# A change to a kernel

A Trainium2 kernel in raw Bass. Each change is traced through the code before it is run; then its result is given, and at the end why.

## The inputs

From the reference program:

~~~python
D_MODEL = 2048
BATCH = 1
SEQ = 256
DEPTH = 1
PLE_DIM = 256
ATTN_HEADS = 16
ATTN_KV_HEADS = 4
ATTN_HEAD_DIM = 64
ATTN_GROUP = ATTN_HEADS // ATTN_KV_HEADS
ATTN_Q_WIDTH = ATTN_HEADS * ATTN_HEAD_DIM
ATTN_KV_WIDTH = ATTN_KV_HEADS * ATTN_HEAD_DIM
WINDOW = 128
ATTN_BLOCK = 128
ROPE_THETA = 10000.0
HGRN_WIDTH = D_MODEL // 2
HGRN_EXPAND = 128
HGRN_HEADS = HGRN_WIDTH // HGRN_EXPAND
HGRN_DK = HGRN_EXPAND
HGRN_DV = HGRN_WIDTH // HGRN_HEADS
HGRN_CHUNK = 64
D_FF = ((8 * D_MODEL + 3 * 256 - 1) // (3 * 256)) * 256
RMS_EPS = 1e-6
IN_SIZES = (ATTN_Q_WIDTH, ATTN_KV_WIDTH, ATTN_KV_WIDTH,
            HGRN_HEADS * HGRN_DK, HGRN_HEADS * HGRN_DK, HGRN_HEADS * HGRN_DV, HGRN_HEADS * HGRN_DV,
            D_MODEL, D_MODEL)
IN_WIDTH = sum(IN_SIZES)
DEPTH_2 = 2
D_FOURIER = D_MODEL // 2
FOURIER_GROUPS = 8
FOURIER_GROUP_DIM = D_FOURIER // FOURIER_GROUPS
V_HEAD_DIM = 128
D_ATTN = D_MODEL // 2
N_HEADS = D_ATTN // V_HEAD_DIM
QK_NOPE_DIM = 128
def setup_inputs(seed=0):
    out = dict(first_inputs(seed))
    for name, value in second_inputs(seed + 1).items():
        if name != "x":
            out[name + "_2"] = value
    return out
def setup_inputs(seed=0):
    import zlib
    import numpy as np
    out = dict(_drawn_inputs(seed))
    spreads = {}
    factors = {'attn_sinks': 3.077,
     'hgrn_gnorm': 3.795,
     'g_mix_post': 3.887,
     'g_ffn_pre': 3.934,
     'g_ffn_post': 5.387,
     'g_ple_pre': 8.0,
     'g_ple_post': 5.672,
     'b_ada_2': 8.0,
     'q_norm_2': 8.0,
     'w_q_b_2': 4.884,
     'kv_norm_2': 8.0}
    for name, (base, spread) in spreads.items():
        noise = np.random.default_rng([zlib.crc32(name.encode()), seed]).standard_normal(out[name].shape)
        drawn = base * np.exp(spread * noise) if base else spread * noise
        out[name] = __import__('jax').numpy.asarray(drawn.astype(out[name].dtype))
    for name, factor in factors.items():
        out[name] = (out[name] * factor).astype(out[name].dtype)
    return out
~~~

## The kernel

This version passes the check below. Parts that the changes do not touch are left out, as marked.

~~~python
from contextlib import ExitStack
from collections import deque
import numpy as np
import concourse.bass as bass
from concourse import mybir
F32 = mybir.dt.float32
F32R = mybir.dt.float32r
I32 = mybir.dt.int32
ALU = mybir.AluOpType
ACTF = mybir.ActivationFunctionType
AX = mybir.AxisListType
P = 128
D = 2048
DFF = 5632
NRAW = 4
NSPL = 4
LEAD = 3
SLACK = 4.0
EPS = 1e-6
MAGIC = 12582912.0
ALPHA = 4.0 ** 0.25
TWO_PI = 2.0 * np.pi
# ... lines 23 to 26 left out
LEVELS = (64, 32, 16, 8, 4, 2, 1)
K_ID, K_U, K_ONE, K_AM, K_HM = 0, 128, 256, 384, 640
K_IF = K_HM + 64 * len(LEVELS)
K_MH = K_IF + 32
K_N = K_MH + 4
# ... lines 32 to 49 left out
    cs = np.concatenate([np.cos(ang) * sc, np.sin(ang) * sc], axis=1).astype(np.float32)
# ... lines 51 to 93 left out
FPARTS = ((0, 4), (4, 8), (8, 11))
# ... lines 95 to 109 left out
def program(nc, A, out, stop=None):
    es = ExitStack()
    with es:
        def sb(name, shape, dt=F32):
            return es.enter_context(nc.sbuf_tensor(name, shape, dt))
        def sem(name):
            return es.enter_context(nc.semaphore(name))
        CST = sb("cst", [P, K_N])
        COLS = sb("cols", [P, 80])
        BCOL = sb("bcol", [P, 96])
        MOD = sb("mod", [P, 96])
        ROPE = sb("rope", [P, 2, 2, 2, 32])
        ST = sb("st", [P, 256])
        RAW = sb("raw", [P, NRAW, 1024])
        WH = sb("wh", [P, NSPL, 1024], F32R)
        WL = sb("wl", [P, NSPL, 1024], F32R)
        HH = sb("hh", [P, 16, 256], F32R)
        HL = sb("hl", [P, 16, 256], F32R)
        AH = sb("ah", [P, 16, 256], F32R)
        AL = sb("al", [P, 16, 256], F32R)
        AR = sb("arena", [P, 88 * 256])
        BANK = [es.enter_context(nc.psum_tensor(f"bank{i}", [P, 512], F32)) for i in range(8)]
# ... lines 132 to 135 left out
        def flatten(ws):
            o = []
            for w in ws:
                if isinstance(w, list):
                    o += flatten(w)
                elif w is not None:
                    o.append(w)
            return o
        clock = dict.fromkeys(("pe", "act", "dve", "pool", "sp", "dma"), 0.0)
        at_ = {}
        def size(ap):
            n = 1
            for d in ap.shape[1:]:
                n *= d
            return n
        def put(eng, f, waits, sig=True, cost=0.1):
            flat = flatten(waits)
            end = max([clock[eng]] + [at_[w] + 0.1 for w in flat if w in at_]) + cost
            clock[eng] = end
            tok = None
            if sig:
                count[eng] += 1
                tok = (esem[eng], count[eng])
                at_[tok] = end + 0.15
            queue[eng].append((f, flat, esem[eng] if sig else None, 1))
            return tok
        def dma(eng, dst, src, s, waits):
            flat = flatten(waits)
            if s not in dsem:
                dsem[s] = [sem(f"d_{s}"), 0]
            dsem[s][1] += 16
            queue[eng].append((lambda e: e.dma_start(dst, src), flat, dsem[s][0], 16))
            clock["dma"] = max([clock["dma"]] + [at_[w] for w in flat if w in at_]) + size(dst) * 4 * dst.shape[0] / 360e3
            tok = (dsem[s][0], dsem[s][1])
            at_[tok] = clock["dma"] + 2.0
            return tok
        def now():
            return [(esem[n], count[n]) for n in esem if count[n]]
        def vcost(eng, ap):
            return 0.1 + size(ap) * (0.0025 if eng == "pool" else 0.00105)
        def mm(o, l, r, start, stop_, *w, sig=False, skip=False):
            return put("pe", lambda e: e.matmul(o, l, r, start=start, stop=stop_, skip_group_check=skip), w, sig,
                       size(r) / 2400.0 * (4 if r.dtype == F32 else 1) + 0.003)
        IDN = CST[:, K_ID:K_ID + P]
        ONES = CST[:, K_ONE:K_ONE + P]
        def tr(o, i, *w, sig=False, idn=None):
            idn = IDN if idn is None else idn
            return put("pe", lambda e: e.transpose(o, i, idn), w, sig, 0.12)
        def act(o, i, f, *w, scale=1.0, bias=None, accum=None):
            def g(e):
                k = {}
                if bias is not None:
                    k["bias"] = bias
                if accum is not None:
                    k["accum_out"] = accum
                return e.activation(o, i, f, scale=scale, **k)
            return put("act", g, w, cost=0.2 + size(o) / 1250.0)
        def tt(o, a, b, op, *w, eng="dve"):
            return put(eng, lambda e: e.tensor_tensor(o, a, b, op), w, cost=vcost(eng, o))
        def ts(o, a, s1, s2, op0, op1, *w, eng="dve"):
            if op1 is None:
                return put(eng, lambda e: e.tensor_scalar(o, a, s1, None, op0), w, cost=vcost(eng, o))
            return put(eng, lambda e: e.tensor_scalar(o, a, s1, s2, op0, op1), w, cost=vcost(eng, o))
        def stt(o, a, s, b, op0, op1, *w):
            return put("dve", lambda e: e.scalar_tensor_tensor(out=o, in0=a, scalar=s, in1=b, op0=op0, op1=op1), w,
                       cost=vcost("dve", o))
        def cp(o, i, *w, eng="dve"):
            if eng == "act":
                return act(o, i, ACTF.Copy, *w)
            return put(eng, lambda e: e.tensor_copy(o, i), w, cost=vcost(eng, o))
        def red(o, i, op, *w, negate=False):
            return put("dve", lambda e: e.tensor_reduce(o, i, AX.X, op, negate=negate), w, cost=vcost("dve", i))
        def kb(off, size):
            return AR[:, off * 256:(off + size) * 256]
        st_at = [0]
        def stat(n):
            o = st_at[0]
            if o + n > 256:
                o = 0
            st_at[0] = o + n
            return ST[:, o:o + n]
# ... lines 217 to 232 left out
            def _(e):
                run(e, "sp")
                if "out" in dsem:
                    e.wait_ge(dsem["out"][0], dsem["out"][1])
            @blk.gpsimd
            def _(e):
                run(e, "pool")
            @blk.scalar
            def _(e):
                run(e, "act")
            @blk.vector
            def _(e):
                run(e, "dve")
            @blk.tensor
            def _(e):
                run(e, "pe")
# ... lines 249 to 251 left out
        def give(n, tok):
            bank_rel[n] = [tok]
            free.append(n)
        chain = deque()
        sides = []
        def step(g):
            try:
                next(g)
                return True
            except StopIteration:
                return False
        force = [False]
        def ready(*toks):
            while not force[0] and any(at_.get(t, 0) > clock["pe"] for t in flatten(toks)):
                yield
        def banks(n, *toks):
            yield from ready(*toks)
            while len(free) < n:
                yield
            return [free.popleft() for _ in range(n)]
        def emitted():
            return sum(len(q) for q in queue.values())
# ... lines 274 to 286 left out
        def until(cond):
            n = 0
            while not cond():
                force[0] = n > 0
                step_all()
                n += 1
                assert n < 5000, "stuck"
            force[0] = False
        def idle():
            until(lambda: not chain and not sides)
        CS = kb(48, 4).rearrange("p (k n) -> p k n", k=2)
        CC = kb(52, 1)
        WF = kb(53, 4).rearrange("p (g n) -> p g n", g=8)
        AB = kb(80, 8).rearrange("p (s g n) -> p s g n", s=2, g=8)
        def prefetch(l, rel):
            dma("pool", CS, A["k_cs"].rearrange("(k p) n -> p k n", p=P), "fc", [rel])
            dma("pool", CC, A["k_cc"], "fc", [rel])
            t_c = dma("pool", WF, A["w_fmix_2"][l].rearrange("g c d -> c g d"), "fc", [rel])
            tk = {"c": t_c}
            def mixes():
                for s in range(2):
                    for g in (0, 4):
                        (bk,) = yield from banks(1, t_c)
                        t = mm(BANK[bk][:, :], CC[:, s * P:(s + 1) * P], WF[:, g:g + 4, :].rearrange("p g n -> p (g n)"),
                               True, True, t_c, bank_rel[bk], sig=True)
                        yield
                        t = cp(AB[:, s, g:g + 4, :].rearrange("p g n -> p (g n)"), BANK[bk][:, :], t, rel, eng="act")
                        give(bk, t)
                tk["ab"] = t
            sides.append(mixes())
            return tk
        class Split:
            def __init__(self, hi, lo):
                self.hi, self.lo = hi, lo
                self.tok = [None] * 16
                self.read = [None] * 16
        H, Y = Split(HH, HL), Split(AH, AL)
# ... lines 324 to 326 left out
        STG = kb(2, 1)[0:16, 0:128]
        t_stg = dma("sp", STG, A["g_mix_pre"].rearrange("a (r c) -> (a r) c", c=P), "stg", [])
        t_x = [dma("sp", X0[:, :, 0:512], xd[:, :, 0:512], "x0", [])]
        STK, STB = kb(0, 1)[:, 0:128], kb(0, 1)[:, 128:256]
# ... lines 331 to 338 left out
        NSTK = at
        t_stk = dma("pool", STB[0:96, :], A["b_ada_2"].rearrange("a (r c) -> (a r) c", c=P), "stk", [])
        POSI, POSF = kb(1, 1)[0:4, 0:128].bitcast(I32), kb(1, 1)[0:4, 128:256]
# ... lines 342 to 344 left out
        POS = ST[:, 248:252]
        LBR = kb(32, 8).rearrange("p (a n) -> p a n", a=2)
# ... lines 347 to 349 left out
        SINK = ST[:, 232:248]
        t_sink = dma("pool", SINK, A["attn_sinks"].partition_broadcast(P).rearrange("p a n -> p (a n)"), "lb", [])
        GN = ST[:, 96:224]
# ... lines 353 to 355 left out
        def stat(n):
            o = st_at[0]
            if o + n > st_lim:
                o = 0
            st_at[0] = o + n
            return ST[:, o:o + n]
        WORK = {}
# ... lines 363 to 375 left out
        ADA = [kb(80, 4), kb(84, 4)]
# ... lines 377 to 434 left out
        CCOL = COLS[:, 48:64]
        def block(name, operand, kts, evac, *args):
            nm, wn, row0, nk, n0, nw = blocks[bi[0]]
            assert nm == name and nk == len(kts), (nm, name, nk)
            a = bi[0] % 2
            bi[0] += 1
            until(lambda: acc_free[a] is not None)
            rel, acc_free[a] = acc_free[a], None
            acc = (BANK[2 * a], BANK[2 * a + 1])
            t = None
            for u in range(0, nk, 2):
                kk = min(2, nk - u)
                g = gu[0]
                lim = where[min(g + LEAD, len(where) - 1)]
                while ptr[0] <= lim:
                    take_item()
                for q in range(kk):
                    kt = kts[u + q]
                    until(lambda: operand.tok[kt] is not None)
                    s = g % NSPL
                    wh = WH[:, s, q * nw:(q + 1) * nw]
                    wl = WL[:, s, q * nw:(q + 1) * nw]
                    for m in range(2):
                        o = acc[m][:, 0:nw]
                        hi = operand.hi[:, kt, m * P:(m + 1) * P]
                        lo = operand.lo[:, kt, m * P:(m + 1) * P]
                        f = u + q == 0
                        e = u + q == nk - 1
                        mm(o, hi, wh, f, False, operand.tok[kt], split_tok[g], rel if f else None)
                        mm(o, hi, wl, False, False)
                        t = mm(o, lo, wh, False, e, sig=(q == kk - 1 and m == 1))
                unit_tok.append(t)
                for q in range(kk):
                    operand.read[kts[u + q]] = t
                gu[0] += 1
                step_all()
            def done(tok):
                acc_free[a] = [tok]
            (sides if name == "pproj" else chain).append(evac(acc, t, done, *args))
        def tr_split(nat, toks, dst, kts, scale=None, bias=None, tmp=None, tmp_rel=None, res=None):
            if not isinstance(toks, list):
                toks = [toks]
            parts = []
            for k0 in range(0, len(kts), 2):
                kk = kts[k0:k0 + 2]
                if not parts:
                    (bk,) = yield from banks(1, toks)
                elif free:
                    (bk,) = yield from banks(1)
                else:
                    for z in parts:
                        put_split(*z)
                    parts = []
                    (bk,) = yield from banks(1)
                b = BANK[bk]
                for q in range(len(kk)):
                    for m in range(2):
                        f = q == 0 and m == 0
                        t = tr(b[:, q * 256 + m * P:q * 256 + (m + 1) * P],
                               nat[:, m, (k0 + q) * P:(k0 + q + 1) * P],
                               toks if f else None, bank_rel[bk] if f else None,
                               sig=(q == len(kk) - 1 and m == 1))
                if res is not None:
                    res["pe"] = t
                parts.append((bk, t, dst, kk, k0, scale, bias, tmp, tmp_rel))
            yield
            for z in parts:
                put_split(*z)
            yield
        def put_split(bk, t, dst, kk, k0, scale, bias, tmp, tmp_rel):
            wr = [dst.read[k] for k in kk]
            n = len(kk)
            assert kk == list(range(kk[0], kk[0] + n))
            hi, lo = dst.hi[:, kk[0]:kk[0] + n, :], dst.lo[:, kk[0]:kk[0] + n, :]
            ps = BANK[bk][:, 0:n * 256].rearrange("p (k t) -> p k t", k=n)
            if bias is not None:
                T = tmp[(k0 // 2) % 2]
                for q in range(n):
                    t = ts(T[:, q * 256:(q + 1) * 256], ps[:, q, :], scale[k0 + q], bias[k0 + q],
                           ALU.mult, ALU.add, t, tmp_rel.get((k0 // 2) % 2))
                give(bk, t)
                T = T.rearrange("p (k t) -> p k t", k=2)[:, 0:n, :]
                th = act(hi, T, ACTF.Copy, t, wr)
                tl = tt(lo, T, hi.bitcast(F32), ALU.subtract, th, wr)
                tmp_rel[(k0 // 2) % 2] = tl
            elif scale is not None:
                for q in range(n):
                    th = act(hi[:, q, :], ps[:, q, :], ACTF.Copy, t, wr, scale=scale[k0 + q])
                for q in range(n):
                    tl = stt(lo[:, q, :], ps[:, q, :], scale[k0 + q], hi[:, q, :].bitcast(F32),
                             ALU.mult, ALU.subtract, th)
                give(bk, tl)
            else:
                th = act(hi, ps, ACTF.Copy, t, wr)
                tl = tt(lo, ps, hi.bitcast(F32), ALU.subtract, th)
                give(bk, tl)
            for k in kk:
                dst.tok[k] = tl
        BNS = ST[:, 96:144].rearrange("p (m c s) -> p m c s", m=2, c=4)
        def bn_stats(m, c, src, *w):
            return put("dve", lambda e: e.bn_stats(BNS[:, m, c, :], src[:, m, c * 512:(c + 1) * 512]), w,
                       cost=0.6)
        def rstd_of(ss, n, *w):
            m = ss.shape[1]
            s, r = stat(m), stat(m)
            t = red(s, ss, ALU.add, *w)
            t = ts(s, s, 1.0 / n, EPS, ALU.mult, ALU.add, t)
            t = tt(r, s, CST[:, K_MH:K_MH + m], ALU.pow, t, eng="pool")
            return r, t
        JUNK = kb(58, 2)
        junk = {"a": None}
        def square_sum(src, accum, *w):
            n = src.shape[-1]
            o = JUNK[:, 0:n]
            junk["a"] = act(o, src, ACTF.Square, *w, junk["a"], accum=accum)
            return junk["a"]
        t_id = t_cst
        def cols_gen():
            bk = free.popleft()
            tr(BANK[bk][:, 0:NSTK], STK[0:NSTK, :], t_stk, t_id, bank_rel[bk], idn=CST[0:NSTK, K_ID:K_ID + NSTK])
            tr(BANK[bk][:, 128:224], STB[0:96, :], idn=CST[0:96, K_ID:K_ID + 96])
            tp = cp(POSF, POSI, t_pos)
            t = tr(BANK[bk][:, 256:260], POSF, tp, idn=CST[0:4, K_ID:K_ID + 4], sig=True)
            t1 = cp(COLS[:, 0:NSTK], BANK[bk][:, 0:NSTK], t)
            cp(BCOL[:, :], BANK[bk][:, 128:224], t)
            t2 = cp(POS, BANK[bk][:, 256:260], t)
            give(bk, t2)
            t_ccol[0] = act(CCOL, CCOL, ACTF.Silu, t1)
            return t2
        def cols_of(name, l=0):
            o = col[name, l]
            return [COLS[:, o + i:o + i + 1] for i in range(min(16, NSTK - o))]
        GM = ST[:, 0:16]
# ... lines 568 to 574 left out
        for c in range(4):
            if c:
                cs = slice(c * 512, (c + 1) * 512)
                t_x.append(dma("sp", X0[:, :, cs], xd[:, :, cs], f"x{c}", []))
            res = {}
            for _ in tr_split(X0[:, :, c * 512:(c + 1) * 512], [t_x[c], t_gm], H, list(range(4 * c, 4 * c + 4)),
                              scale=[GM[:, 4 * c + i:4 * c + i + 1] for i in range(4)], res=res):
                pass
# ... lines 583 to 587 left out
        SS = ST[:, 224:232].rearrange("p (m c) -> p m c", m=2)
# ... lines 589 to 594 left out
        def x_stats():
            for m in range(2):
                for c in range(4):
                    t = square_sum(X0[:, m, c * 512:(c + 1) * 512], SS[:, m, c:c + 1], t_x[c])
                yield
            x_rd.append(t)
            r, t = rstd_of(SS, D, t)
            t = cp(R1, r, t, t_gm)
            first["r1"] = t
            first["nr1"] = ts(NR1, R1, -1.0, None, ALU.mult, None, t)
        def tables():
# ... lines 606 to 608 left out
            RW = kb(40, 2)
# ... lines 610 to 651 left out
        AQT = kb(56, 8).rearrange("p (b s t) -> p b s t", b=2, s=4)
        AKT = kb(64, 2).rearrange("p (b t) -> p b t", b=2)
        AV = kb(66, 2).rearrange("p (m n) -> p m n", m=2)
        TA = kb(40, 4).rearrange("p (m n) -> p m n", m=2)
        TB = kb(44, 4).rearrange("p (m n) -> p m n", m=2)
        TC = kb(68, 4).rearrange("p (m n) -> p m n", m=2)
# ... lines 658 to 663 left out
            def outv(m):
                def f(a, bb):
                    o = TA[:, m, :].rearrange("p (g k z n) -> p k g z n", g=4, k=2, z=2)
                    a5 = a.rearrange("p (k g) z n -> p k g z n", k=2)
                    b5 = bb.rearrange("p (k g) z n -> p k g z n", k=2)
                    return [(o[:, :, :, z, :], a5[:, :, :, z, :], b5[:, :, :, z, :], op)
                            for z, op in ((0, ALU.subtract), (1, ALU.add))]
                return f
# ... lines 672 to 694 left out
            def outv(m):
                def f(a, bb):
                    o = TA[:, m, 0:256].rearrange("p (h z n) -> p h z n", z=2, n=32)
                    return [(o[:, :, z, :], a[:, :, z, :], bb[:, :, z, :], op)
                            for z, op in ((0, ALU.subtract), (1, ALU.add))]
                return f
# ... lines 701 to 719 left out
        ON = kb(48, 8).rearrange("p (m n) -> p m n", m=2)
        on_tok = {}
        def attention(half):
            S = kb(72 + 8 * half, 4).rearrange("p (h k) -> p h k", h=4)
            PT = kb(76 + 8 * half, 4)
# ... lines 725 to 811 left out
        QT = kb(0, 8).rearrange("p (h t) -> p h t", h=8)
        KT = kb(8, 8).rearrange("p (h t) -> p h t", h=8)
        BT = kb(16, 8).rearrange("p (h t) -> p h t", h=8)
        V = kb(24, 8).rearrange("p (m n) -> p m n", m=2)
        HG = kb(32, 8).rearrange("p (m n) -> p m n", m=2)
# ... lines 817 to 831 left out
        chain.append(lb_gen())
        def tpose(src, toks, dsts, rd, eng, scale=None, rel=None):
            for s0 in (0, 2):
                (bk,) = yield from banks(1, toks)
# ... lines 836 to 886 left out
        def ev_hq(acc, tok, done, b):
            for m in range(2):
                t = act(TA[:, m, :], acc[m][:, :], ACTF.Silu, tok, first["r1"], first["rope"], tfree["A"], scale=R1[:, m:m + 1])
            done(t)
            yield
            rd = {}
            yield from tpose(TA, t, QT[:, 4 * b:4 * b + 4, :], rd, "act", scale=float(128 ** -0.5), rel=stk_read)
            tfree["A"] = [rd["pe"]]
            hg_tok["q", b] = rd["tok"]
        def ev_to(acc, tok, done, dst, func, rr, key, rel):
            for m in range(2):
                t = act(dst(m), acc[m][:, :], func, tok, rel(), scale=rr[:, m:m + 1])
            done(t)
            hg_tok[key] = t
            yield
# ... lines 902 to 913 left out
        def hgrn(b):
            E = kb(64 + 4 * b, 4)
            S = kb(72 + 4 * b, 4).rearrange("p (h m t) -> p h m t", h=4, m=2)
            X = kb(80 + 2 * b, 2).rearrange("p (h t) -> p h t", h=4)
# ... lines 918 to 924 left out
                def cut(z):
                    w = z.rearrange("p h t -> p (h t)").rearrange("p (n z l) -> p n z l", z=2, l=L)
                    return w[:, :, 0, :], w[:, :, 1, :]
# ... lines 928 to 997 left out
            O = E.rearrange("p (m n) -> p m n", m=2)
# ... lines 999 to 1010 left out
            SQ = S.rearrange("p h m t -> p (h m t)")
# ... lines 1012 to 1030 left out
        GA = kb(40, 16).rearrange("p (m n) -> p m n", m=2)
        gb_place = [kb(56, 4), kb(60, 4), kb(0, 4), kb(4, 4)]
        GB = [z.rearrange("p (m n) -> p m n", m=2) for z in gb_place]
# ... lines 1034 to 1037 left out
        for n in range(4):
            if n == 2:
                until(lambda: not sides)
                g_rel[0] = now()
            block("gates", H, list(range(16)), ev_to, lambda m, n=n: GB[n][:, m, :], ACTF.Sigmoid,
                  R1, ("gb", n), lambda: g_rel[0])
# ... lines 1044 to 1047 left out
        XR = kb(64, 16).rearrange("p (m n) -> p m n", m=2)
        ph3 = now()
        t_x2 = [dma("pool", XR[:, m, :], xd[:, m, :], f"xr{m}", [ph3]) for m in range(2)]
        def ev_a(acc, tok, done, n):
            for m in range(2):
                o = GA[:, m, n * 512:(n + 1) * 512]
                t = tt(o, acc[m][:, :], o, ALU.mult, tok, hg_tok["ga", n])
            done(t)
            hg_tok["ma", n] = t
            yield
        def ev_b(acc, tok, done, n):
# ... lines 1059 to 1062 left out
            for m in range(2):
                o = GA[:, m, n * 512:(n + 1) * 512]
                t = tt(o, GB[n][:, m, :], o, ALU.add, t, hg_tok["ma", n], eng="pool")
            yield
            for k in range(4 * n, 4 * n + 4):
                H.tok[k] = None
            yield from tr_split(GA[:, :, n * 512:(n + 1) * 512], t, H, list(range(4 * n, 4 * n + 4)))
            hg_tok["m_rd"] = now()
        if stop is None or stop in ("mix", "ffn", "ple", "l0"):
            for k in range(16):
# ... lines 1073 to 1076 left out
            YR = kb(16, 16).rearrange("p (m n) -> p m n", m=2)
            GR = kb(32, 8)
            row_rel = [ph3]
            y_tok = {}
            def ev_post(acc, tok, done, n, t_row):
                rel = now() if n == 0 else None
                for m in range(2):
                    t1 = square_sum(acc[m][:, :], SS[:, m, n:n + 1], tok, rel)
                    t = tt(YR[:, m, n * 512:(n + 1) * 512], acc[m][:, :], GR[:, n * 512:(n + 1) * 512], ALU.mult,
                           tok, t1, t_row, rel)
                done(t)
                y_tok[n] = [t, t1]
                yield
            def residual(dst, scale, x_tok, nxt):
                while len([k for k in y_tok if isinstance(k, int)]) < 4:
                    yield
                tks = [t for n in range(4) for t in y_tok[n]]
                r, t_r = rstd_of(SS, D, tks)
                def add(n):
                    cs = slice(n * 512, (n + 1) * 512)
                    for m in range(2):
                        t = stt(XR[:, m, cs], YR[:, m, cs], r[:, m:m + 1], XR[:, m, cs], ALU.mult, ALU.add,
                                t_r, tks, x_tok)
                    nxt[n] = t
                    if scale is None:
                        for m in range(2):
                            nxt["bn"] = bn_stats(m, n, XR, t)
                add(0)
                for n in range(4):
                    if n < 3:
                        add(n + 1)
                    if scale is not None:
                        yield from tr_split(XR[:, :, n * 512:(n + 1) * 512], nxt[n], dst,
                                            list(range(4 * n, 4 * n + 4)), scale=scale[4 * n:4 * n + 4])
                y_tok.clear()
                nxt["y_rd"] = now()
                if scale is None:
                    return
                for m in range(2):
                    for n in range(4):
                        t = square_sum(XR[:, m, n * 512:(n + 1) * 512], SS[:, m, n:n + 1], nxt[n], t_r)
                r2, t = rstd_of(SS, D, t)
                nxt["r"] = cp(R1, r2, t, nxt["y_rd"])
            def row_load(name, l, place, key, rel):
                return dma("pool", place, A[name][l:l + 1, :].partition_broadcast(P).rearrange("p a n -> p (a n)"),
                           key, [rel])
            def clear(op):
                for k in range(16):
                    op.tok[k] = None
            t_row = row_load("g_mix_post", 0, GR, "row", ph3)
            for n in range(4):
                block("wo", H, list(range(16)), ev_post, n, t_row)
            clear(Y)
            nx = {}
            chain.append(residual(Y, cols_of("g_ffn_pre"), t_x2, nx))
            until(lambda: "r" in nx)
            if stop == "mix":
                idle()
                return finish()
        if stop is None or stop in ("ffn", "ple", "l0"):
            G_ = [kb(0, 4).rearrange("p (m n) -> p m n", m=2), kb(4, 4).rearrange("p (m n) -> p m n", m=2)]
            U_ = [kb(8, 4).rearrange("p (m n) -> p m n", m=2), kb(12, 4).rearrange("p (m n) -> p m n", m=2)]
            E_ = kb(40, 16).rearrange("p (m n) -> p m n", m=2)
# ... lines 1140 to 1142 left out
            def ev_gate(acc, tok, done, c):
                for m in range(2):
                    t = act(G_[c % 2][:, m, :], acc[m][:, :], ACTF.Silu, tok, g_free[c % 2], frel,
                            scale=R1[:, m:m + 1])
                gk[c] = t
                done(t)
                yield
            def ev_up(acc, tok, done, c, kt0):
                for m in range(2):
                    t = stt(U_[c % 2][:, m, :], acc[m][:, :], R1[:, m:m + 1], G_[c % 2][:, m, :], ALU.mult,
                            ALU.mult, tok, gk[c], u_free[c % 2], frel)
                done(t)
                g_free[c % 2] = [t]
                yield
                res = {}
                yield from tr_split(U_[c % 2], t, H, list(range(kt0, kt0 + 4)), res=res)
                u_free[c % 2] = [res["pe"]]
            t_row = row_load("g_ffn_post", 0, GR, "row", nx["y_rd"])
            ya = {}
            def ev_down(acc, tok, done, n, part, t_row):
                cs = slice(n * 512, (n + 1) * 512)
                if part == 0:
                    for m in range(2):
                        t = cp(YR[:, m, cs], acc[m][:, :], tok, frel, eng="act")
                elif part == 1:
                    for m in range(2):
                        t = tt(YR[:, m, cs], acc[m][:, :], YR[:, m, cs], ALU.add, tok, ya[n])
                else:
                    for m in range(2):
                        t = tt(YR[:, m, cs], acc[m][:, :], YR[:, m, cs], ALU.add, tok, ya[n])
                    done(t)
                    yield
                    for m in range(2):
                        t = square_sum(YR[:, m, cs], SS[:, m, n:n + 1], t)
                    for m in range(2):
                        t1 = tt(YR[:, m, cs], YR[:, m, cs], GR[:, cs], ALU.mult, t, t_row, eng="pool")
                    y_tok[n] = [t, t1]
                    return
                ya[n] = t
                done(t)
                yield
            for part, (p0, p1) in enumerate(FPARTS):
# ... lines 1185 to 1189 left out
                if part == 2:
                    PN = kb(56, 2).rearrange("p (m n) -> p m n", m=2)
                    t_p = dma("pool", PN, A["p"][0, 0].rearrange("(m p) n -> p m n", p=P), "pn", [frel])
                    clear_k = [14, 15]
                    for k in clear_k:
                        H.tok[k] = None
                    chain.append(tr_split(PN, t_p, H, clear_k))
                for n in range(4):
                    block("down", H, list(range(4 * (p1 - p0))), ev_down, n, part, t_row)
            clear(Y)
            nx = {}
# ... lines 1201 to 1205 left out
            def ev_p(acc, tok, done, n):
                for m in range(2):
                    t = cp(E_[:, m, n * 512:(n + 1) * 512], acc[m][:, :], tok, eng="act")
                e_tok[n] = t
                done(t)
                yield
            for n in range(4):
                block("pproj", H, [14, 15], ev_p, n)
            until(lambda: "r" in nx and len(e_tok) == 4)
            t_row = row_load("g_ple_post", 0, GR, "row", nx["y_rd"])
            prel, t_rp = nx["y_rd"], nx["r"]
            def ev_pg(acc, tok, done, n):
                G = G_[n % 2]
                for m in range(2):
                    t = act(G[:, m, :], acc[m][:, :], ACTF.Sigmoid, tok, t_rp, prel, scale=R1[:, m:m + 1])
                done(t)
                yield
                cs = slice(n * 512, (n + 1) * 512)
                for m in range(2):
                    t1 = tt(YR[:, m, cs], G[:, m, :], E_[:, m, cs], ALU.mult, t, e_tok[n], prel)
                yield
                for m in range(2):
                    t = square_sum(YR[:, m, cs], SS[:, m, n:n + 1], t1)
                for m in range(2):
                    t1 = tt(YR[:, m, cs], YR[:, m, cs], GR[:, cs], ALU.mult, t, t_row, eng="pool")
                y_tok[n] = [t, t1]
            for n in range(4):
                block("pgate", Y, list(range(16)), ev_pg, n)
            until(lambda: len(y_tok) == 4)
            mix = prefetch(0, now())
            nx = {}
            chain.append(residual(None, None, None, nx))
            until(lambda: not chain)
        def layer(l, bn_tok, tk):
            x_tok = now()
            t_c = tk["c"]
            MV = ST[:, 144:148].rearrange("p (m s) -> p m s", m=2)
            LR, NM, VE = ST[:, 148:150], ST[:, 150:152], ST[:, 152:154]
            def ln_of(t):
                for m in range(2):
                    t = put("dve", lambda e, m=m: e.bn_aggr(MV[:, m, :], BNS[:, m, :, :].rearrange("p c s -> p (c s)")), [t])
                t = ts(VE, MV[:, :, 1], EPS, None, ALU.add, None, t)
                t = tt(LR, VE, CST[:, K_MH:K_MH + 2], ALU.pow, t, eng="pool")
                return stt(NM, MV[:, :, 0], -1.0, LR, ALU.mult, ALU.mult, t)
            sh = [MOD[:, 48 * l + i:48 * l + i + 1] for i in range(16)]
            sc1 = [MOD[:, 48 * l + 16 + i:48 * l + 17 + i] for i in range(16)]
            until(lambda: (l, 5) in mod_tok)
            t_mod = [mod_tok[l, c] for c in range(6)]
            TX = [kb(0, 4).rearrange("p (m n) -> p m n", m=2), kb(4, 4).rearrange("p (m n) -> p m n", m=2)]
            TT2 = [kb(8, 2), kb(10, 2)]
            tmp_rel = {}
            def pre():
                t = ln_of(bn_tok)
                rd = [x_tok, x_tok]
                tn = {}
                def norm(n):
                    for m in range(2):
                        tn[n] = act(TX[n % 2][:, m, :], XR[:, m, n * 512:(n + 1) * 512], ACTF.Identity, t, rd[n % 2],
                                    scale=LR[:, m:m + 1], bias=NM[:, m:m + 1])
                norm(0)
                for n in range(4):
                    if n < 3:
                        norm(n + 1)
                    res = {}
                    yield from tr_split(TX[n % 2], [tn[n]] + t_mod + x_tok, H, list(range(4 * n, 4 * n + 4)),
                                        scale=sc1[4 * n:4 * n + 4], bias=sh[4 * n:4 * n + 4], tmp=TT2,
                                        tmp_rel=tmp_rel, res=res)
                    rd[n % 2] = [res["pe"]]
            clear(H)
            clear(Y)
            chain.append(pre())
            FY = kb(12, 8).rearrange("p (m n) -> p m n", m=2)
            CU = [kb(37, 2), kb(39, 2)]
            def ev_u(acc, tok, done, n):
                for m in range(2):
                    t = cp(FY[:, m, n * 512:(n + 1) * 512], acc[m][:, :], tok, x_tok, eng="act")
                tk["u", n] = t
                done(t)
                yield
            def fourier():
                cu_rel = [x_tok, x_tok]
                while ("u", 1) not in tk or "ab" not in tk:
                    yield
# ... lines 1289 to 1313 left out
            QN = kb(29, 8).rearrange("p (h t) -> p h t", h=8)
            QR = kb(20, 4).rearrange("p (h t) -> p h t", h=4)
            KR = kb(24, 1)
            VN = kb(54, 8).rearrange("p (m n) -> p m n", m=2)
            ZT = kb(80, 4).rearrange("p (m n) -> p m n", m=2)
            TQ = kb(0, 4).rearrange("p (m n) -> p m n", m=2)
            TR_ = kb(4, 4).rearrange("p (m n) -> p m n", m=2)
            TS = kb(8, 4).rearrange("p (m n) -> p m n", m=2)
            KN = kb(45, 8).rearrange("p (h t) -> p h t", h=8)
            fr = {"q": None, "r": None}
            SQ2 = ST[:, 156:158].unsqueeze(2)
            RQ, RK = ST[:, 160:162], ST[:, 162:164]
            VQ = ST[:, 164:166]
            def rms2(ss, n, out_, t):
                t = ts(VQ, ss, 1.0 / n, EPS, ALU.mult, ALU.add, t)
                return tt(out_, VQ, CST[:, K_MH:K_MH + 2], ALU.pow, t, eng="pool")
            def ev_cq(acc, tok, done):
                pr = now()
                for m in range(2):
                    act(TQ[:, m, :], acc[m][:, :], ACTF.Copy, tok, pr)
                    t = square_sum(acc[m][:, :], SQ2[:, m, :], tok)
                done(t)
                yield
                tk["rq"] = rms2(ST[:, 156:158], 512, RQ, t)
                res = {}
                yield from tr_split(TQ, t, Y, [8, 9, 10, 11], scale=cols_of("q_norm_2", l), res=res)
                fr["q"] = [res["pe"], tk["rq"]]
# ... lines 1341 to 1348 left out
                def outv(m):
                    def f(a, bb):
                        o = TS[:, m, 128:256].rearrange("p (d z n) -> p d z n", d=2, z=2)
                        return [(o[:, d, z, :], a[:, 0, z, :], bb[:, 0, z, :], op) for d in range(2)
                                for z, op in ((0, ALU.subtract), (1, ALU.add))]
                    return f
# ... lines 1355 to 1421 left out
            YA = kb(37, 8).rearrange("p (m n) -> p m n", m=2)
            SCL = float(192 ** -0.5)
            def mla(half):
                PB = kb(25 + 2 * half, 2).rearrange("p (h k) -> p h k", h=2)
                PT = kb(62, 2) if half else kb(84, 2)
# ... lines 1427 to 1478 left out
            def stat2(n):
                o = s2[0]
                s2[0] = (o + n) % 24
                return ST[:, 166 + o:166 + o + n]
# ... lines 1483 to 1487 left out
            def note():
                while "fy" not in tk:
                    yield
                tk["fy_now"] = now()
# ... lines 1492 to 1507 left out
            def ev_za(acc, tok, done, n):
# ... lines 1509 to 1518 left out
                zrel[0] = [t]
                yield from tr_split(YA[:, :, cs], t, Y, list(range(8 + 4 * n, 12 + 4 * n)))
            for z in range(2):
                block("zf", H, list(range(16)), ev_zf, z)
# ... lines 1523 to 1533 left out
            until(lambda: ("v", 3) in tk)
            wrel = [now()]
            GW, LG, LB = kb(0, 8), kb(32, 8), kb(40, 8)
            Z = kb(16, 16).rearrange("p (m n) -> p m n", m=2)
            DG = kb(8, 2)
            def gate_row():
                t_d = wrel
                for n in range(4):
                    o = DG.rearrange("p (a n) -> p a n", a=4)
                    gc = MOD[:, 48 * l + 32 + 4 * n:48 * l + 36 + 4 * n]
                    t = tt(o, IDN.unsqueeze(1).to_broadcast([P, 4, P]), gc.unsqueeze(2).to_broadcast([P, 4, P]),
                           ALU.mult, t_d, t_mod)
                    yield
                    (bk,) = yield from banks(1, t)
# ... lines 1548 to 1553 left out
            sides.append(gate_row())
            late = {}
            y_tk = {}
            def ev_o(acc, tok, done, n):
                while "za_done" not in tk or ("gw", n) not in tk:
                    yield
                cs = slice(n * 512, (n + 1) * 512)
                for m in range(2):
                    t = tt(Z[:, m, cs], acc[m][:, :], GW[:, cs], ALU.mult, tok, tk["gw", n], tk["za_done"])
                done(t)
                for m in range(2):
                    t = stt(Z[:, m, cs], XR[:, m, cs], ALPHA, Z[:, m, cs], ALU.mult, ALU.add, t)
                for m in range(2):
                    t = put("dve", lambda e, m=m, n=n, cs=cs: e.bn_stats(BNS[:, m, n, :], Z[:, m, cs]), [t])
                y_tk[n] = t
                yield
            def note2():
                tk["za_done"] = now()
                late["g"] = row_load("ln_g_2", l, LG, "rowg", tk["za_done"])
                late["b"] = row_load("ln_b_2", l, LB, "rowb", tk["za_done"])
                late["mix"] = prefetch(1, tk["za_done"]) if l == 0 else None
                return
                yield
            chain.append(note2())
            for n in range(4):
                block("wo2", Y, list(range(16)), ev_o, n)
            until(lambda: not chain)
            t0 = ln_of(y_tk[3])
            od = out.rearrange("b (m p) d -> p (b m) d", p=P)
            tn = {}
            def norm(n):
                for m in range(2):
                    cs = slice(n * 512, (n + 1) * 512)
                    tn[n, m] = act(Z[:, m, cs], Z[:, m, cs], ACTF.Identity, t0, scale=LR[:, m:m + 1],
                                   bias=NM[:, m:m + 1])
            norm(0)
            for n in range(4):
                cs = slice(n * 512, (n + 1) * 512)
                if n < 3:
                    norm(n + 1)
                for m in (1, 0):
                    t = tt(Z[:, m, cs], Z[:, m, cs], LG[:, cs], ALU.mult, tn[n, m], late["g"])
                    tn[n, m] = tt(XR[:, m, cs], Z[:, m, cs], LB[:, cs], ALU.add, t, late["b"],
                                  eng="pool" if m else "dve")
                if l == 1:
                    for m in (0, 1):
                        dma("sp", od[:, m, cs], XR[:, m, cs], "out", [tn[n, m]])
                elif n:
                    for m in (0, 1):
                        t = bn_stats(m, n - 1, XR, tn[n - 1, m])
            if l == 0:
                for m in (0, 1):
                    t = bn_stats(m, 3, XR, tn[3, m])
            return t, late["mix"]
        if stop == "ple":
            return finish()
        mix = layer(0, nx["bn"], mix)
        if stop is None:
            layer(1, mix[0], mix[1])
        finish()
_INS = ["x", "p", "positions", "g_mix_pre", "w_in", "attn_sinks", "hgrn_lb_logits", "hgrn_gnorm",
# ... lines 1615 to 1618 left out
def kernel(**inputs):
# ... lines 1620 to 1625 left out
    for name, a in data.items():
        arrays[f"in_{name}"] = a
        aps[name] = nc.dram_tensor(f"in_{name}", a.shape, mybir.dt.from_np(a.dtype), kind="ExternalInput").ap()
    o = nc.dram_tensor("out_0", (1, 256, 2048), F32, kind="ExternalOutput").ap()
# ... lines 1630 to 1632 left out
~~~

## The check

Each version is built for the chip and then run in the instruction-level simulator with its race detector on. The run must end, and the outputs must be finite and agree with the reference within bounds. A version can fail by a data race, a semaphore race, a deadlock, NaN or inf, wrong values, a read of memory that it has not written, or a refusal by the build. The simulator fills memory that was never written with NaN and refuses most reads of bytes that still belong to an earlier tile. The race detector takes semaphore waits and drains, with what follows from them, as order. Queue order serves between TensorE's matmuls and transposes, except in the row-tile case below; on another engine it does not order a compute instruction's write after an earlier compute instruction's read, whatever the distance. It also counts as data races, when nothing orders them, two engines on one PSUM bank and 32-partition quadrant, reads included; two matmuls from different row tiles of one tiling mode into one bank and quadrant; and two Pool instructions in which different Q7 cores both read or both write the same 16 partitions, the cores being counted from each operand's start partition. A wait on an engine's compute instruction covers its earlier compute instructions. Most reads of SBUF or PSUM bytes last written under another tensor's name are refused, padding included.

## Change 1, to the kernel above

~~~diff
--- before.py
+++ after.py
@@ -509,9 +509,11 @@
             ps = BANK[bk][:, 0:n * 256].rearrange("p (k t) -> p k t", k=n)
             if bias is not None:
                 T = tmp[(k0 // 2) % 2]
-                for q in range(n):
-                    t = ts(T[:, q * 256:(q + 1) * 256], ps[:, q, :], scale[k0 + q], bias[k0 + q],
-                           ALU.mult, ALU.add, t, tmp_rel.get((k0 // 2) % 2))
+                assert n == 2
+                r = tmp_rel.get((k0 // 2) % 2)
+                t1 = act(T[:, 256:512], ps[:, 1, :], ACTF.Identity, t, r, scale=scale[k0 + 1], bias=bias[k0 + 1])
+                t0 = ts(T[:, 0:256], ps[:, 0, :], scale[k0], bias[k0], ALU.mult, ALU.add, t, r)
+                t = [t0, t1]
                 give(bk, t)
                 T = T.rearrange("p (k t) -> p k t", k=2)[:, 0:n, :]
                 th = act(hi, T, ACTF.Copy, t, wr)
@@ -1094,13 +1096,22 @@
                 r, t_r = rstd_of(SS, D, tks)
                 def add(n):
                     cs = slice(n * 512, (n + 1) * 512)
+                    if scale is None:
+                        t1 = act(YR[:, 1, cs], YR[:, 1, cs], ACTF.Copy, t_r, tks, scale=r[:, 1:2])
+                        t1 = tt(XR[:, 1, cs], YR[:, 1, cs], XR[:, 1, cs], ALU.add, t1, x_tok, eng="pool")
+                        t = stt(XR[:, 0, cs], YR[:, 0, cs], r[:, 0:1], XR[:, 0, cs], ALU.mult, ALU.add,
+                                t_r, tks, x_tok)
+                        nxt[n] = [t, t1]
+                        bn_stats(0, n, XR, t)
+                        if n:
+                            bn_stats(1, n - 1, XR, nxt[n - 1])
+                        if n == 3:
+                            nxt["bn"] = bn_stats(1, n, XR, t1)
+                        return
                     for m in range(2):
                         t = stt(XR[:, m, cs], YR[:, m, cs], r[:, m:m + 1], XR[:, m, cs], ALU.mult, ALU.add,
                                 t_r, tks, x_tok)
                     nxt[n] = t
-                    if scale is None:
-                        for m in range(2):
-                            nxt["bn"] = bn_stats(m, n, XR, t)
                 add(0)
                 for n in range(4):
                     if n < 3:
@@ -1227,15 +1238,16 @@
                 for m in range(2):
                     t = square_sum(YR[:, m, cs], SS[:, m, n:n + 1], t1)
                 for m in range(2):
-                    t1 = tt(YR[:, m, cs], YR[:, m, cs], GR[:, cs], ALU.mult, t, t_row, eng="pool")
+                    t1 = tt(YR[:, m, cs], YR[:, m, cs], GR[:, cs], ALU.mult, t, t_row, eng="dve" if n == 3 else "pool")
                 y_tok[n] = [t, t1]
             for n in range(4):
                 block("pgate", Y, list(range(16)), ev_pg, n)
             until(lambda: len(y_tok) == 4)
-            mix = prefetch(0, now())
+            p_tok = now()
             nx = {}
             chain.append(residual(None, None, None, nx))
             until(lambda: not chain)
+            mix = prefetch(0, p_tok)
         def layer(l, bn_tok, tk):
             x_tok = now()
             t_c = tk["c"]
@@ -1259,15 +1271,17 @@
                 rd = [x_tok, x_tok]
                 tn = {}
                 def norm(n):
-                    for m in range(2):
-                        tn[n] = act(TX[n % 2][:, m, :], XR[:, m, n * 512:(n + 1) * 512], ACTF.Identity, t, rd[n % 2],
-                                    scale=LR[:, m:m + 1], bias=NM[:, m:m + 1])
+                    cs = slice(n * 512, (n + 1) * 512)
+                    tn[n] = [act(TX[n % 2][:, 0, :], XR[:, 0, cs], ACTF.Identity, t, rd[n % 2],
+                                 scale=LR[:, 0:1], bias=NM[:, 0:1]),
+                             ts(TX[n % 2][:, 1, :], XR[:, 1, cs], LR[:, 1:2], NM[:, 1:2], ALU.mult, ALU.add,
+                                t, rd[n % 2], eng="pool")]
                 norm(0)
                 for n in range(4):
                     if n < 3:
                         norm(n + 1)
                     res = {}
-                    yield from tr_split(TX[n % 2], [tn[n]] + t_mod + x_tok, H, list(range(4 * n, 4 * n + 4)),
+                    yield from tr_split(TX[n % 2], tn[n] + t_mod + x_tok, H, list(range(4 * n, 4 * n + 4)),
                                         scale=sc1[4 * n:4 * n + 4], bias=sh[4 * n:4 * n + 4], tmp=TT2,
                                         tmp_rel=tmp_rel, res=res)
                     rd[n % 2] = [res["pe"]]
@@ -1582,7 +1596,7 @@
             od = out.rearrange("b (m p) d -> p (b m) d", p=P)
             tn = {}
             def norm(n):
-                for m in range(2):
+                for m in (1, 0):
                     cs = slice(n * 512, (n + 1) * 512)
                     tn[n, m] = act(Z[:, m, cs], Z[:, m, cs], ACTF.Identity, t0, scale=LR[:, m:m + 1],
                                    bias=NM[:, m:m + 1])
@@ -1592,7 +1606,8 @@
                 if n < 3:
                     norm(n + 1)
                 for m in (1, 0):
-                    t = tt(Z[:, m, cs], Z[:, m, cs], LG[:, cs], ALU.mult, tn[n, m], late["g"])
+                    t = tt(Z[:, m, cs], Z[:, m, cs], LG[:, cs], ALU.mult, tn[n, m], late["g"],
+                           eng="pool" if m else "dve")
                     tn[n, m] = tt(XR[:, m, cs], Z[:, m, cs], LB[:, cs], ALU.add, t, late["b"],
                                   eng="pool" if m else "dve")
                 if l == 1:
~~~

### Trace

1. The diff, in order.
 - `put_split`, bias branch: the DVE `ts` loop over both 256-column halves becomes one ACT `Identity` for q=1 and one DVE `ts` for q=0. It touches `BANK[bk]` and `T` (TT2, `kb(8,2)`/`kb(10,2)`).
 - `residual.add` with scale None: m=1 goes through ACT (in place in YR) and then Pool; m=0 stays on DVE; `bn_stats` is reordered.
 - `ev_pg`: the row multiply for n=3 moves to DVE.
 - `prefetch(0, ...)` is called after the residual, with an earlier `now()` as `p_tok`.
 - `pre.norm`: m=1 of TX moves to Pool; `tn[n]` becomes a list.
 - Tail `norm`: m order is 1, 0; the m=1 multiply by LG moves to Pool.

2. `put_split`, shapes and build. `kts` is `list(range(4n, 4n+4))` taken in twos, so n is 2 on every bias call and `assert n == 2` holds. The only caller that passes `bias` is `pre()`. `scale[k0 + 1]` and `bias[k0 + 1]` are `[P,1]` columns of MOD, and the helper `act` passes `bias` through. `T[:, 256:512]` is `[P,256]`, as is `ps[:, 1, :]`. `[t0, t1]` is flattened by `give` and by `flatten` on later waits. Nothing here is refused.

3. `put_split`, the PSUM source. `ps = BANK[bk][:, 0:512]`, and each `BANK[i]` is `[P,512]` F32, which is 2048 bytes per partition, exactly one bank. `ps[:, 0, :]` is bytes 0-1023 and `ps[:, 1, :]` is bytes 1024-2047 of that same bank, all four quadrants. Question: is anything ordered between the ACT read and the DVE read?

4. The waits are compared. The ACT line is `t1 = act(T[:, 256:512], ps[:, 1, :], ..., t, r, ...)`, with `t` the TensorE token of the last transpose and `r` the old `tl`. The DVE line is `t0 = ts(T[:, 0:256], ps[:, 0, :], ..., t, r)`. The ACT result is bound to `t1`, so `t` in the second line is still the TensorE token; the wait names neither `t1` nor any ACT count. First trip, n=0, k0=0: `r` is None and both engines wait on the same PE value. Second part, k0=2: `r` is None again, for index 1. Third, k0=0 of n=1: `r` is the first part's `tl`, a DVE token that both wait on, still giving no edge between the pair. The last trip, n=3, k0=2, has the same form.

5. Could an indirect chain order them? ACT's queue holds earlier `norm` work and the prior part's `th`. DVE's earlier `tl` waits on that earlier `th`, not on the new `t1`. The new `t1` waits only on `t` and `r`, neither of which follows the new `t0`. The joint wait `[t0, t1]` comes only at `th`, after both reads. So neither direction has an edge. The Trainium skill (PSUM page) states that two engines on one bank and quadrant collide even for read against read and for disjoint columns, and the check counts it. The other printed `put_split` branches show the contrast: `stt(lo...)` waits `th` before reading `ps`. This one is a finding.

6. `T` itself. ACT writes columns 256-511 and DVE writes 0-255, disjoint in SBUF. The old readers of T are `th` (ACT) and `tl` (DVE), and `tl` waits `th`; `r = tl` covers both. This closes.

7. `add` with scale None. ACT writes `YR[:, 1, cs]` in place after `t_r, tks`; the tokens in `y_tok` cover the YR writers for n=0..3. `r` is written by Pool `pow`, whose token is `t_r`. Pool then waits `t1` and writes `XR[:, 1, cs]`; both Pool inputs are SBUF. Earlier XR readers and writers (squares, transposes) precede the `pgate` results through R1 and Y. DVE works on m=0 only. This closes.

8. `bn_stats` order. n=0: (0,0). n=1: (0,1), (1,0). n=2: (0,2), (1,1). n=3: (0,3), (1,2), (1,3). All eight BNS slots are written, the last token is (1,3), and a wait on it covers the earlier DVE ones. `nxt[n-1]` includes the Pool token. The values are complete.

9. `ev_pg`, n=3: DVE waits `t`, the ACT `square_sum` for m=1, which covers m=0's read too, and `t_row`. `y_tok[3] = [t, t1]` names the DVE token. This closes.

10. `prefetch` moved. CS is 48-51, CC 52, WF 53-56 and AB 80-87. E_ (40-55) was last read by `ev_pg`, PN (56-57) earlier still, and `p_tok` is taken after `len(y_tok) == 4`, so it counts those. The residual touches YR (16-31), XR (64-79), ST and BNS, none overlapping. `mix["ab"]` appears through `sides`, and `fourier` loops until it is there. This holds.

11. `pre.norm`. Pool reads XR and LR/NM after `t` (DVE `stt`, which waits the Pool `pow`) and writes TX m=1 after `rd[n % 2]`, the PE token for the last reads of that buffer. `tn[n]` lists both engines, and `tr_split` passes it to `banks` and to the first transpose of each part. Scalars and tensors are in SBUF, legal for Pool. This closes.

12. Tail. Z m=1 is multiplied on Pool after `tn[n, 1]` and `late["g"]`, then added on Pool with a wait on `t`. Z m=0 stays on DVE. `norm(n + 1)` touches other columns. The output DMA waits `tn[n, m]`. This closes.

13. Weighing. The residual, prefetch, normalisation and tail hunks have their orders. The unordered ACT/DVE reads of one bank occur in all eight `put_split` calls of each layer, on every schedule, and no printed line joins them. The values would be right in arithmetic and all bytes are written, so no other kind competes. `run` is partly left out, but the waits handed to it are explicit. The forecast is a data race, as a PSUM bank conflict, in layer 0's first split.

Verdict before the run: it fails with a data race (chance of passing: 4 in 100).

### Result

The version failed with a data race.

~~~text
PsumBankConflict: PSUM bank conflict (core 0): Activation READ(bank6) and the earlier DVE READ(bank6) both use PSUM bank 6, partitions 0-31, and nothing orders them: the earlier instruction is DVE instruction #1200 and engine Activation is only synchronized with DVE instructions through #1199.
Prior Instruction I-7695 : DVE TensorScalarPtr wait:S[s_pe]>=667 out=[dt.float32@arena_set+2048:[[22528, 128], [1, 256]]] in=[dt.float32@bank6_set:[[512, 128], [1, 256]], dt.float32@mod_set+16:[[96, 128], [1, 1]], dt.float32@mod_set:[[96, 128], [1, 1]]] op0=AluOpType.mult reverse0=False op1=AluOpType.add reverse1=False apply_transpose=False is_tensor_scalar_addr=False is_scalar_tensor_tensor=False is_tensor_tensor_scan=False negate_second_output=False  update:S[s_dve]++1
Current Instruction I-4186 : ACT Activation wait:S[s_pe]>=667 out=[dt.float32@arena_set+2304:[[22528, 128], [1, 256]]] in=[dt.float32@bank6_set+256:[[512, 128], [1, 256]], dt.float32@mod_set+1:[[96, 128], [1, 1]], dt.float32@mod_set+17:[[96, 128], [1, 1]], 0] func=ActivationFunctionType.Identity  update:S[s_act]++1
~~~

## Trying a fix

Steps 3 to 5 found this fault. In bank6, t0 is DVE instruction #1200, t1 the Activation read at +256. Both wait only for s_pe 667; Activation knows DVE through #1199. A repair needs one edge between the reads: t0 waiting on t1 keeps the split across engines.

~~~diff
--- before.py
+++ after.py
@@ -513,5 +513,5 @@
                 r = tmp_rel.get((k0 // 2) % 2)
                 t1 = act(T[:, 256:512], ps[:, 1, :], ACTF.Identity, t, r, scale=scale[k0 + 1], bias=bias[k0 + 1])
-                t0 = ts(T[:, 0:256], ps[:, 0, :], scale[k0], bias[k0], ALU.mult, ALU.add, t, r)
+                t0 = ts(T[:, 0:256], ps[:, 0, :], scale[k0], bias[k0], ALU.mult, ALU.add, t, r, t1)
                 t = [t0, t1]
                 give(bk, t)
~~~

The wait on `t1` puts the DVE read of each bank after the ACT read, in all eight calls per layer. ACT's own waits, `t` and the older `r`, never lead to the new `t0`, so no cycle arises. No tile, count of signals or value changes. The remaining risk is a fault in the other hunks or behind left-out lines that this first race hid; steps 7 to 12 find their orders closed. Chance of passing: 88 in 100.

The patched version passed the check.

The run confirms that one wait on `t1` in the `t0` line orders the pair, and the check passed with the rest of the change in place; the patched version was not run on a chip. The patch cures the fault. It gives up the overlap of the two PSUM reads within a part, but keeps the work divided between ACT and DVE. The same edge could run the other way, with `t1` waiting on `t0`. No run tested the other hunks alone.

## Why change 1 failed

The deciding rule is in the Trainium skill (PSUM page) and in the check: two engines in one bank and quadrant need an order, reads included. Before the change both reads of the bank were on DVE, and ACT read only `T`, after the last of them.

On a chip, overlapping ACT and DVE reads raise `PSUM_COLLISION` and mostly return wrong data. The same PE value releases both reads here, so harm is likely (not run).

The trace in hindsight. The forecast was right, by the true cause. Steps 3 to 5 decided it, and step 13 placed it in layer 0's first split, which the `mod_set` offsets confirm. Step 2 is false in one detail: `give` does not flatten `[t0, t1]`, it stores the list nested by `bank_rel[n] = [tok]`, and `flatten` opens it at the later wait; its conclusion that nothing is refused stands. Step 7 is false where it says that DVE works on m=0 only: `bn_stats(1, ...)` on DVE reads the m=1 half of XR that Pool wrote. Each such read waits on the Pool token, through `nxt[n - 1]` or `t1`, so the order is closed. Step 11 is false for n=0 and n=1, where `rd[n % 2]` is `x_tok`, the counts taken by `now()` at the start of the layer; only from n=2 on is it the PE token. The Pool write is ordered in both cases. Recounted: 512 fp32 is 2048 bytes; there are four groups of two parts, so eight bias calls of `put_split` per layer. The patched version keeps the other hunks and passes, so the simulator found no fault in what steps 7 to 12 closed (residual, `bn_stats` order, `ev_pg`, `prefetch`, Pool normalisation, tail), though no run tested them one by one. Step 13 noted that `run` is partly left out; the message's printed waits settle that point.

To carry over. When work on one PSUM tile is divided between ACT and DVE, check whether the halves share a bank and quadrant, and whether the waits order one engine's access after the other's, directly or through other instructions; disjoint columns and read-only access do not make it safe.
